# A change to a kernel

A Trainium2 kernel in Tile. Each change is traced through the code before it is run; then its result is given, and at the end why.

## The inputs

From the reference program:

~~~python
D_MODEL = 1024
BATCH = 1
SEQ = 512
DEPTH = 1
MIX_WIDTH = D_MODEL
GMLP_WIDTH = MIX_WIDTH // 2
RWKV_WIDTH = MIX_WIDTH - GMLP_WIDTH
HEAD_DIM = 64
GMLP_HEADS = GMLP_WIDTH // HEAD_DIM
RWKV_HEADS = RWKV_WIDTH // HEAD_DIM
CHUNK = 128
DECAY_LORA = 32
ICLR_LORA = 32
GATE_LORA = 96
RWKV_PROJ = 3 * RWKV_WIDTH + DECAY_LORA + ICLR_LORA + GATE_LORA
IN_WIDTH = 2 * GMLP_WIDTH + RWKV_PROJ
N_GROUPS = 4
EXPERTS_PER_GROUP = 8
N_EXPERTS = N_GROUPS * EXPERTS_PER_GROUP
TOP_K = 2
EXPERT_HIDDEN = 512
MOE_BLOCK = 128
RMS_EPS = 1e-6
LN_EPS = 1e-5
GN_EPS = 64e-5
DEPTH_2 = 2
PLE_DIM = 256
N_EVEN = (DEPTH_2 + 1) // 2
N_ODD = DEPTH_2 // 2
SSD_HEADS = 16
SSD_HEAD_DIM = 64
SSD_INNER = SSD_HEADS * SSD_HEAD_DIM
SSD_GROUPS = 2
SSD_HPG = SSD_HEADS // SSD_GROUPS
SSD_STATE = 128
SSD_CONV = 4
SSD_CHUNK = 128
SSD_XBC = SSD_INNER + 2 * SSD_GROUPS * SSD_STATE
SC_DIM = 1024
SC_CONV = 3
MIX_IN = SSD_INNER + SSD_XBC + SSD_HEADS + 3 * SC_DIM
MIX_OUT = SSD_INNER + SC_DIM
def setup_inputs(seed=0):
    out = dict(first_inputs(seed))
    for name, value in second_inputs(seed + 1).items():
        if name != "x":
            out[name + "_2"] = value
    return out
def setup_inputs(seed=0):
    import zlib
    import numpy as np
    out = dict(_drawn_inputs(seed))
    spreads = {}
    factors = {'ada_b': 4.974,
     'norm1_g': 3.462,
     'gmlp_ln_w': 7.621,
     'gmlp_ln_b': 29.05,
     'gmlp_bs': 3.46,
     'rwkv_w2': 6.962,
     'rwkv_a0': 2.727,
     'rwkv_k_k': 26.138,
     'rwkv_k_a': 5.449,
     'rwkv_gn_w': 27.071,
     'rwkv_gn_b': 46.335,
     'norm2_g': 3.524,
     'router_group_b': 8.0,
     'router_expert_b': 22.628,
     'ssd_conv_b_2': 8.0,
     'ssd_d_2': 4.399,
     'ssd_norm_w_2': 29.595,
     'b_qkv_2': 8.0,
     'attn_sinks_2': 8.0,
     'b_o_2': 5.052,
     'b_ple_gate_2': 8.0}
    for name, (base, spread) in spreads.items():
        noise = np.random.default_rng([zlib.crc32(name.encode()), seed]).standard_normal(out[name].shape)
        drawn = base * np.exp(spread * noise) if base else spread * noise
        out[name] = jnp.asarray(drawn.astype(out[name].dtype))
    for name, factor in factors.items():
        out[name] = (out[name] * factor).astype(out[name].dtype)
    return out
~~~

## The kernel

This version passes the check below. Parts that the changes do not touch are left out, as marked.

~~~python
import math
from contextlib import ExitStack
from itertools import zip_longest
import numpy as np
import concourse.bass as bass
import concourse.tile as tile
from concourse import mybir
F32 = mybir.dt.float32
F32R = mybir.dt.float32r
BF16 = mybir.dt.bfloat16
I32 = mybir.dt.int32
U32 = mybir.dt.uint32
AF = mybir.ActivationFunctionType
OP = mybir.AluOpType
AX = mybir.AxisListType
PSUM = bass.MemoryType.PSUM
T = 512
WT = 1024
D = 1024
DC = D // 128
E05 = math.exp(-0.5)
ALPHA = 4.0 ** 0.25
PV = {}
_pv_n = 0
def _pv(name, cols):
    global _pv_n
    PV[name] = (_pv_n, cols)
    _pv_n += cols
# ... lines 29 to 36 left out
NPV = _pv_n
_zr = 1024
WIN_GROUPS = [np.arange(_zr + 1536, _zr + 1664), np.arange(_zr + 1568, _zr + 1696)]
# ... lines 40 to 43 left out
WIN_HEAD = [((0, 1), range(4)), ((2, 3), range(4)), ((4,), range(8)), ((0, 1), range(4, 8)), ((2, 3), range(4, 8))]
WOUT_A = 6
def k_split(n, kk=8):
    return [min(WT // n, kk - k) for k in range(0, kk, WT // n)]
def pack_cols(w, groups):
    out = []
    for g in groups:
        k = 0
        for kt in k_split(len(g), w.shape[0] // 128):
            out.append(w[k * 128:(k + kt) * 128][:, g].reshape(kt, 128, len(g)).transpose(1, 0, 2).reshape(128, -1))
            k += kt
    return np.concatenate(out, axis=1)
CONST = {}
def _const_array(which):
    p = np.arange(128)[:, None]
    q = np.arange(128)[None, :]
    ph, q64 = p % 64, np.arange(64)[None, :]
    row = lambda v: np.broadcast_to(np.asarray(v, np.float32)[None, :], (128, len(v)))
    if which == "c0":
        parts = [("ident", (p == q)), ("ones", np.ones((128, 128))), ("su", (p <= q))]
# ... lines 64 to 74 left out
    elif which == "c2":
        parts = [
            ("before", (p < q)),
            ("io128", row(np.arange(128))),
            ("io16", row(np.arange(16))),
            ("io32", row(np.arange(32))),
            ("io4b", row(np.arange(4) - 4)),
            ("io8b", row(np.arange(8) - 8)),
            ("tok", np.arange(4)[None, :] * 128 + p),
        ]
# ... lines 85 to 92 left out
CONSTS = {n: _const_array(n) for n in ("c0", "c1", "c2", "c3")}
QPERM = np.concatenate([np.arange(64 * h, 64 * h + 64) for c_ in range(2) for i_ in range(4)
# ... lines 95 to 98 left out
    def pv(v):
        return np.asarray(v).reshape(-1, 128).T
# ... lines 101 to 148 left out
class Core:
    def __init__(self, tc, ctx, A):
        self.tc, self.nc, self.A, self.ctx = tc, tc.nc, A, ctx
        nc = self.nc
        pool = lambda **k: ctx.enter_context(tc.tile_pool(**k))
        self.cp = pool(name="cp", bufs=1)
        self.psx = None
        self.pvt = self.cp.tile([128, NPV], F32, name="pvt")
        nc.sync.dma_start(self.pvt, A["pv"])
        self.cst = {}
        self.const("c0", self.cp)
    def const(self, n, pool):
        self.cst[n] = pool.tile([128, CONSTS[n].shape[1]], F32, name="cst_" + n)
        self.nc.sync.dma_start(self.cst[n], self.A[n])
    def c(self, n):
        w, o, m = CONST[n]
        return self.cst[w][:, o:o + m]
    def pv(self, n, i=None):
        o, m = PV[n]
        return self.pvt[:, o:o + m] if i is None else self.pvt[:, o + i:o + i + 1]
    def open_x(self):
        self.xs = ExitStack()
        self.xp = self.xs.enter_context(self.tc.tile_pool(name="xp", bufs=1, side="right", reuse_waits="tile"))
        self.x = self.xp.tile([128, DC, T], F32, name="x")
    def close_x(self):
        self.xs.close()
    def banks(self, **n):
        if self.psx:
            self.psx.close()
        self.psx = ExitStack()
        self.ctx.push(self.psx)
        self.psp = {k: self.psx.enter_context(self.tc.tile_pool(name="ps_" + k, bufs=v, space=PSUM))
                    for k, v in n.items()}
    def weights(self, es, raw, hi, lo):
        self.raw, self.hip, self.lop = ([es.enter_context(self.tc.tile_pool(name=n, bufs=b, reuse_waits="tile"))]
                                        for n, b in (("raw", raw), ("hip", hi), ("lop", lo)))
    def mm(self):
        return self.psp["mm"].tile([128, T], F32, name="mm")
    def aux(self, tag="aux"):
        return self.psp[tag].tile([128, T], F32, name=tag)
    def wtile(self, pools, dt, name):
        return pools[0].tile([128, WT], dt, name=name)
    def load(self, src, kt, n):
        r = self.wtile(self.raw, F32, "raw")
        self.nc.sync.dma_start(r[:, :kt * n].rearrange("p (k n) -> p k n", k=kt), src)
        return r, kt, n
    def conv(self, r, kt, n):
        nc = self.nc
        m = kt * n
        hi, lo = self.wtile(self.hip, F32R, "whi"), self.wtile(self.lop, F32R, "wlo")
        nc.scalar.activation(hi[:, :m], r[:, :m], AF.Copy)
        nc.vector.tensor_tensor(lo[:, :m], r[:, :m], hi[:, :m], op=OP.subtract)
        return [(hi[:, i * n:(i + 1) * n], lo[:, i * n:(i + 1) * n]) for i in range(kt)]
    def prep(self, src, kt, n):
        return self.conv(*self.load(src, kt, n))
    def prep_cols(self, w, c0, n, k0=0, kn=None):
        kn = kn or w.shape[0] // 128
        per = WT // n
        out = []
        k = k0
        while k < k0 + kn:
            kt = min(per, k0 + kn - k)
            out += self.prep(w[k * 128:(k + kt) * 128, c0:c0 + n].rearrange("(k p) n -> p k n", p=128), kt, n)
            k += kt
        return out
    def mm3(self, ps, w, xh, xl, start, stop):
        nc = self.nc
        h, l = w
        nc.tensor.matmul(ps, h, xh, start=start, stop=False)
        nc.tensor.matmul(ps, h, xl, start=False, stop=False)
        nc.tensor.matmul(ps, l, xh, start=False, stop=stop)
    def split(self, src, xh, xl):
        self.nc.scalar.activation(xh, src, AF.Copy)
        self.nc.vector.tensor_tensor(xl, src, xh, op=OP.subtract)
    def linear(self, ws, x, evac, k_outer=False):
        n = ws[0][0].shape[1]
        nm = n // 128
        K = len(ws)
# ... lines 227 to 234 left out
        else:
            for m in range(nm):
# ... lines 237 to 239 left out
                evac(m, ps)
    def rsqrt(self, v, r0, tmp=None):
        nc = self.nc
        nc.scalar.activation(r0, v, AF.Abs_reciprocal_sqrt)
        if tmp is None:
            nc.vector.tensor_tensor(v, v, r0, op=OP.mult)
            nc.vector.scalar_tensor_tensor(v, v, -0.5, r0, op0=OP.mult, op1=OP.mult)
        else:
            nc.scalar.activation(tmp, r0, AF.Square)
            nc.vector.scalar_tensor_tensor(v, v, -0.5, tmp, op0=OP.mult, op1=OP.mult)
        nc.vector.scalar_tensor_tensor(r0, v, 1.5, r0, op0=OP.add, op1=OP.mult)
        return r0
class Weave:
    HOP = 0.15
    def __init__(self):
        self.now, self.done, self.tasks, self.beats, self.free = 0.0, set(), [], [], dict(v=0.0, a=0.0)
    def add(self, name, gen, after=(), pace=None, lead=0.0):
        self.tasks.append(dict(name=name, gen=gen, after=set(after), ready=None, pace=pace, lead=lead))
    def beat(self, gen, start, period):
        self.beats.append([start, period, gen])
    def then(self, ops):
        at = self.now
        for op in ops.split():
            at = max(at + self.HOP, self.free[op[0]]) + float(op[1:])
            self.free[op[0]] = at
        return at + self.HOP if ops else at
# ... lines 266 to 277 left out
                    t["ready"] = self.now
            t = min(can, key=lambda t: t["ready"] - (t["lead"] if t["ready"] <= self.now else 0.0))
            self.now = max(self.now, t["ready"])
            r = next(t["gen"], None)
            if r is None:
                self.tasks.remove(t)
                self.done.add(t["name"])
            elif isinstance(r, str):
                t["after"].add(r)
            else:
                self.now += r[0]
                t["ready"] = t["ready"] + t["pace"] if t["pace"] else self.then(r[1])
                if len(r) > 2:
                    self.then(r[2])
    def end(self):
        for b in self.beats:
            for _ in b[2] or ():
                pass
def rms(K, t, xs, out):
    nc, c = K.nc, K.c
    ss = K.aux()
    for k in range(DC):
        sq = t(k % 2)
        nc.scalar.activation(sq, xs[k], AF.Square)
        nc.tensor.matmul(ss, c("ones"), sq, start=(k == 0), stop=(k == DC - 1))
    v = t(2)
    nc.vector.tensor_scalar(v, ss, 1.0 / D, 1e-6, op0=OP.mult, op1=OP.add)
    r = K.rsqrt(v, t(3), t(0))
    for k in range(DC):
        nc.vector.tensor_tensor(out(k), xs[k], r, op=OP.mult)
def first(K, dbg):
    tc, nc, A = K.tc, K.nc, K.A
    K.banks(mm=2, aux=2, inv=1, ix=1, it=1, seq=1)
    es = ExitStack()
    K.weights(es, 3, 3, 3)
    pool = lambda **k: es.enter_context(tc.tile_pool(**k))
    act = pool(name="act", bufs=8)
    er = ExitStack()
    rw = er.enter_context(tc.tile_pool(name="rw", bufs=1))
    rw2 = er.enter_context(tc.tile_pool(name="rw2", bufs=3))
    rt_ = ExitStack()
    rt = rt_.enter_context(tc.tile_pool(name="rt", bufs=2))
    t = lambda n: rt.tile([128, T], F32, name="s_" + n, bufs=2)
    pvt = K.pvt
    K.const("c1", rw)
    c, pv = K.c, K.pv
    xin = []
    for h in range(2):
        for i in range(4):
            k = 4 * h + i
            xt = act.tile([128, T], F32, name="xl")
            nc.sync.dma_start(xt, A["xT"][128 * k:128 * k + 128, :])
            xin.append(xt)
    mod = K.cp.tile([128, 48], F32, name="mod")
    def ada_half(f):
        acc = rw.tile([128, 512], F32, name="acc")
        pr = K.aux("seq")
        for k in range(8):
            r1, r2 = t(("cs", "kk")[k % 2]), t(("sg", "a")[k % 2])
            for r, o in ((r1, 512 * f), (r2, 1024 + 512 * f)):
                nc.sync.dma_start(r, A["ada_w"][k * 128:(k + 1) * 128, o:o + 512])
            if k == 0:
                nc.vector.tensor_scalar(acc, r1, pv("c", 0), None, op0=OP.mult)
            else:
                nc.vector.scalar_tensor_tensor(acc, r1, pv("c", k), acc, op0=OP.mult, op1=OP.add)
            nc.tensor.matmul(pr[:1], pv("c", k), r2, start=(k == 0), stop=(k == 7))
            yield
        row = t("e1")
        nc.scalar.activation(row[:1], pr[:1], AF.Copy)
        pm = K.aux()
        for i in range(4):
            nc.tensor.matmul(pm[:, i:i + 1], acc[:, i * 128:(i + 1) * 128], c("ones")[:, :1], start=True, stop=True)
        for i in range(4):
            nc.tensor.matmul(pm[:, 4 + i:5 + i], row[:1, i * 128:(i + 1) * 128], c("ones")[:1, :1],
                             start=True, stop=True)
        nc.vector.tensor_tensor(mod[:, :16].rearrange("p (m f i) -> p m f i", m=2, f=2)[:, :, f],
                                pm[:, :8].rearrange("p (m i) -> p m i", m=2),
                                pv("ada_b")[:, :16].rearrange("p (m f i) -> p m f i", m=2, f=2)[:, :, f], op=OP.add)
    def ada_steps(c0, n):
        acc = rw.tile([128, n], F32, name="acc")
        for k in range(8):
            r, _, _ = K.load(A["ada_w"][k * 128:(k + 1) * 128, None, c0:c0 + n], 1, n)
            if k == 0:
                nc.vector.tensor_scalar(acc, r[:, :n], pv("c", 0), None, op0=OP.mult)
            else:
                nc.vector.scalar_tensor_tensor(acc, r[:, :n], pv("c", k), acc, op0=OP.mult, op1=OP.add)
            yield 0, 0
        ps = K.aux()
        m = n // 128
        for i in range(m):
            nc.tensor.matmul(ps[:, i:i + 1], acc[:, i * 128:(i + 1) * 128], c("ones")[:, :1], start=True, stop=True)
        o = c0 // 128
        nc.vector.tensor_tensor(mod[:, o:o + m], ps[:, :m], pv("ada_b")[:, o:o + m], op=OP.add)
    h = []
    def modulate(f):
        G = K.cp.tile([128, 4], F32, name=f"nG{f}")
        nc.vector.scalar_tensor_tensor(G, mod[:, 8 + 4 * f:12 + 4 * f], 1.0, pv("norm1_g")[:, 4 * f:4 * f + 4],
                                       op0=OP.add, op1=OP.mult)
        for i in range(4):
            k = 4 * f + i
            xn = nt_(k % 2)
            if k % 2:
                nc.scalar.activation(xn, xin[k], AF.Identity, scale=G[:, i:i + 1], bias=mod[:, k:k + 1])
            else:
                nc.vector.tensor_scalar(xn, xin[k], G[:, i:i + 1], mod[:, k:k + 1], op0=OP.mult, op1=OP.add)
            xh = act.tile([128, T], F32R, name="xh")
            xl = act.tile([128, T], F32R, name="xl")
            K.split(xn, xh, xl)
            h.append((xh, xl))
    nt_ = lambda i: t(("bt", "dm", "kt", "e1")[i])
    rms(K, nt_, xin, lambda k: xin[k])
    for _ in ada_half(0):
        pass
    off = [0]
    for g in WIN_GROUPS:
        off.append(off[-1] + len(g) * 8)
    def win_head(i):
        return K.prep(A["w_in"][:, i * WT:(i + 1) * WT].rearrange("p (k n) -> p k n", k=8), 8, 128)
    def win(g):
        n = len(WIN_GROUPS[g])
        ws, o = [], off[g]
        for kt in k_split(n):
            ws += K.prep(A["w_in"][:, o:o + kt * n].rearrange("p (k n) -> p k n", k=kt), kt, n)
            o += kt * n
        return ws
    def wout(m):
        if m < 8:
            o = m * WOUT_A * 128
            return K.prep(A["w_out_a"][:, o:o + WOUT_A * 128].rearrange("p (k n) -> p k n", k=WOUT_A), WOUT_A, 128)
        m -= 8
        return K.prep(A["w_out_b"][m * 128:(m + 1) * 128, None, :], 1, 1024)
# ... lines 409 to 411 left out
    AHEAD = 2
    def take():
        while todo and len(made) < AHEAD + 1:
            made.append(todo.pop(0)())
        return made.pop(0)
    omm = rw.tile([128, 14], F32, name="omm")
    o = PV["mu_l0"][0]
    nc.vector.tensor_scalar(omm, pvt[:, o:o + 14], -1.0, 1.0, op0=OP.mult, op1=OP.add)
    oka = rw.tile([128, 4], F32, name="oka")
    nc.vector.tensor_scalar(oka, pv("k_a"), -1.0, 1.0, op0=OP.mult, op1=OP.add)
    def shift(ps, out, name, i):
        col = PV[name][0] + i
        nc.scalar.activation(out, ps, AF.Copy, scale=omm[:, col - o:col - o + 1])
        nc.vector.scalar_tensor_tensor(out[:, 1:], ps[:, :T - 1], pvt[:, col:col + 1], out[:, 1:],
                                       op0=OP.mult, op1=OP.add)
    wa2 = rw.tile([64, 512], F32, name="wa2")
    nc.gpsimd.dma_start(wa2, A["wa2"])
    g2 = rw.tile([128, 512], F32, name="g2")
    nc.gpsimd.memset(g2[:32], 0.0)
    nc.gpsimd.dma_start(g2[32:], A["g2"])
    lx = rw.tile([128, T], F32, name="lx")
    lg = rw.tile([128, T], F32, name="lg")
    heads = [K.mm(), K.mm(), K.aux("inv"), K.aux("ix"), K.aux("it")]
    def head(ms, f, tiles):
        for i in range(4):
            for m in ms:
                w = tiles[m][i] if m < 4 else tiles[m][4 * f + i]
                K.mm3(heads[m], w, *h[4 * f + i], start=(f + i == 0), stop=(f + i == 4))
                yield
# ... lines 441 to 452 left out
    tiles = [t0[:4], t0[4:], t1[:4], t1[4:], tv]
# ... lines 454 to 459 left out
    Z = {}
    yT = {}
    keep = lambda n: rw2.tile([128, T], F32, name="q_" + n)
    for _ in head((2, 3, 4), 1, tiles):
        pass
    for m in range(3):
        Z[0, m] = rt.tile([128, T], F32, name="z_" + "rkv"[m])
        shift(heads[2 + m], Z[0, m], ("mu_r", "mu_k", "mu_v")[m], 0)
    def lin_pair(j):
        for m in range(3):
            ws = take()
            ps = K.mm()
            for k in range(8):
                K.mm3(ps, ws[k], *h[k], start=(k == 0), stop=(k == 7))
                if k < 7:
                    yield (0.64, "", "a0.95 v1.13") if k == 0 else (0.64, "")
            o = rt.tile([128, T], F32, name="z_" + "rkv"[m])
            shift(ps, o, ("mu_r", "mu_k", "mu_v")[m], j)
            Z[j, m] = o
            yield (0.64, "", "a0.57 v0.66") if m < 2 else (0.64, "a0.57 v0.66")
    c8 = lambda t: t.rearrange("p (c t) -> p c t", t=64)
    HS = (slice(0, 64), slice(64, 128))
    CC = [slice(i * 64, (i + 1) * 64) for i in range(8)]
    mb = lambda n, w=8: c(n)[:, None, :].to_broadcast([128, w, 64])
    ST = {}
    def prod(l, r, same=False, bank="aux"):
        ps = K.aux(bank)
        for cc in CC:
            for s in HS:
                nc.tensor.matmul(ps[s, cc], l[s, cc], r[s] if same else r[s, cc], start=True, stop=True)
        return ps
    def tok(src, o):
        ps = K.aux()
        for cc in CC:
            for s in HS:
                nc.tensor.matmul(ps[s, cc], src[s, cc], c("i64")[s], start=True, stop=True)
        nc.scalar.activation(o, ps, AF.Copy)
        return o
    def rwkv_a(j):
# ... lines 499 to 502 left out
        sg = t("sg")
        nc.scalar.activation(sg, ps, AF.Sigmoid, bias=pv("w0", j))
        yield 0.43, "", "a1.85"
        ps = K.aux()
        nc.tensor.matmul(ps, wa2[32:64, js], lx[32:64], start=True, stop=True)
        a = t("a")
        nc.scalar.activation(a, ps, AF.Sigmoid, bias=pv("a0", j))
        kk = t("kk")
        nc.vector.tensor_scalar(kk, k, pv("k_k", j), None, op0=OP.mult)
# ... lines 512 to 515 left out
        nc.vector.tensor_tensor_scan(cs, c("cstart"), sg, 0.0, op0=OP.mult, op1=OP.add)
        dm = t("dm")
        nc.vector.tensor_tensor(c8(dm), c8(cs), c8(cs)[:, :, 31:32].to_broadcast([128, 8, 64]), op=OP.subtract)
        fc = rw2.tile([128, 8], F32, name="q_fc")
        nc.vector.tensor_tensor(fc[:, :7, None], c8(dm)[:, :7, 63:64], c8(cs)[:, 1:, 31:32], op=OP.add)
        nc.vector.tensor_tensor(sg, dm, sg, op=OP.subtract)
        ps = K.aux()
        nc.tensor.matmul(ps, c("bd"), sq, start=True, stop=True)
        nc.vector.tensor_scalar(sq, ps, 1e-24, None, op0=OP.max)
        yield 0.85, "v0.6 v0.6 v0.1 v0.6 v0.6"
        bt = t("bt")
        ri = K.rsqrt(sq, t("e1"), bt)
        e1 = t("cs")
        nc.scalar.activation(e1, dm, AF.Exp, scale=-E05)
        nc.scalar.activation(dm, dm, AF.Exp, scale=E05)
        nc.scalar.activation(sg, sg, AF.Exp, scale=-E05)
        nc.scalar.activation(fc[:, :7], fc[:, :7], AF.Exp, scale=-E05)
        e1i, ep = dm, sg
        art = rw2.tile([128, 8, 2, 64], F32, name="q_art")
        nc.vector.tensor_tensor(kk, kk, ri, op=OP.mult)
        nc.vector.tensor_tensor(bt, kk, a, op=OP.mult)
        nc.vector.tensor_tensor(art[:, :, 1, :], c8(r), c8(e1), op=OP.mult)
        nc.vector.tensor_tensor(bt, bt, e1i, op=OP.mult)
        nc.vector.scalar_tensor_tensor(art[:, :, 0, :], c8(kk), -1.0, c8(ep), op0=OP.mult, op1=OP.mult)
# ... lines 540 to 542 left out
        nt = rw.tile([128, T], F32, name="s_nt", bufs=2)
# ... lines 544 to 558 left out
        ST[j] = dict(nt=nt)
        nc.scalar.activation(a, a, AF.Identity, scale=pv("k_a", j), bias=oka[:, j:j + 1])
        k2 = a
        nc.vector.tensor_tensor(k2, k, a, op=OP.mult)
# ... lines 563 to 568 left out
        yield 1.28, "a0.7 v0.6 v0.6", "v0.66 a0.5"
        ktt = tok(kt, t("dm"))
        yield 1.28, "", "a0.5"
        aak, ark = t("cs"), t("e1")
        yield from within(kt, aak, ark)
        ps = K.aux()
# ... lines 575 to 578 left out
        S = keep("S")
        nc.scalar.activation(S, prod(ktt, vt), AF.Copy)
        yield 1.28, "", "a0.5"
        U, y1 = keep("U"), rw2.tile([128, T], F32, name="q_y1", bufs=4)
# ... lines 583 to 587 left out
    def part(t, sz, w=None):
        n = t.shape[1]
        if w is None:
            return t.rearrange("p (c b s) -> p c b s", c=8, s=sz)
        if n == 64:
            return t.rearrange("p (b u s) -> p b u s", u=2, s=sz)[:, :, w, :]
        return t.rearrange("p (c b u s) -> p c b u s", c=8, u=2, s=sz)[:, :, :, w, :]
    def rwkv_inv(j):
        nt = ST[j]["nt"]
        X, XT = rw.tile([128, T], F32, name="s_X"), keep("XT")
# ... lines 598 to 603 left out
        def halves(l, r, sz, w, bank):
            ps = K.aux(bank)
            rh = part(r, sz, w)
            for ch in range(8):
                for s in HS:
                    nc.tensor.matmul(ps[s, ch * 32:(ch + 1) * 32], l[s, CC[ch]], rh[s, ch], start=True, stop=True)
            return part(ps[:, :256], sz)
        for sz in (2, 4, 8, 16, 32):
            P = rw.tile([128, T], F32, name="s_P")
# ... lines 613 to 652 left out
    def rwkv_out(j):
# ... lines 654 to 656 left out
        py = K.aux()
# ... lines 658 to 666 left out
        nc.vector.tensor_tensor(y, py, y, op=OP.add)
# ... lines 668 to 671 left out
        sq = rw.tile([128, T], F32, name="o_sq")
# ... lines 673 to 676 left out
        ri = K.rsqrt(sq, rw.tile([128, T], F32, name="o_ri"))
# ... lines 678 to 685 left out
    def gmlp_v(q):
        wv = take()
        for b in range(4):
# ... lines 689 to 698 left out
            if q == 0:
                vn.append(rw.tile([128, 512], F32, name="vn", bufs=4))
# ... lines 701 to 704 left out
            st = rw2.tile([128, 6], F32, name="gst")
            nc.vector.bn_stats(st, v)
            ag = rw2.tile([128, 2], F32, name="gag")
            nc.vector.bn_aggr(ag, st)
            sd = rw2.tile([128, 1], F32, name="gsd")
            nc.vector.tensor_scalar(sd, ag[:, 1:2], 1e-5, None, op0=OP.add)
            rs = K.rsqrt(sd, rw2.tile([128, 1], F32, name="grs"))
            nc.vector.tensor_scalar(v, v, ag[:, 0:1], rs, op0=OP.subtract, op1=OP.mult)
    gm = []
    def gmlp_u():
        lnr = [t("dm"), t("e1")]
        r_ = A["ln_rows"]
        for i in range(2):
# ... lines 718 to 732 left out
        for m in range(4):
# ... lines 734 to 741 left out
            for b in range(4):
                for s in range(2):
                    nc.tensor.matmul(pm[s * 64:(s + 1) * 64, b * 128:(b + 1) * 128],
                                     vn[b][:, (2 * m + s) * 64:(2 * m + s + 1) * 64],
                                     wsT[m // 2][:, (2 * (m % 2) + s) * 128:(2 * (m % 2) + s + 1) * 128],
                                     start=True, stop=True)
            g = t(("dm", "e1")[m // 2])
            nc.vector.tensor_tensor(g.rearrange("p (b t) -> p b t", b=4), pm.rearrange("p (b t) -> p b t", b=4),
                                    bst[:, None, m * 128:(m + 1) * 128].to_broadcast([128, 4, 128]), op=OP.add)
# ... lines 751 to 755 left out
    def fin(i, y):
        xh = act.tile([128, T], F32R, name="xh")
        xl = act.tile([128, T], F32R, name="xl")
        K.split(y, xh, xl)
        yT[i] = (xh, xl)
    def add_x(m, ps):
        nc.vector.scalar_tensor_tensor(K.x[:, m, :], ps, mod[:, 16 + m:17 + m], K.x[:, m, :], op0=OP.mult, op1=OP.add)
    def out_a():
        for m in range(8):
            ws = take()
            ps = K.mm()
            for k in range(WOUT_A):
                K.mm3(ps, ws[k], *yT[k], start=(k == 0), stop=(k == WOUT_A - 1))
                yield (0.64, "", "a0.95 v1.13") if k == 0 else (0.64, "")
            add_x(m, ps)
# ... lines 771 to 773 left out
        after = [DENSE[i - 1] for i in [DENSE.index(n)] if i] + dict(L2=["A0"], L3=["A1"], u=["A3"]).get(n, [])
# ... lines 775 to 785 left out
    K.open_x()
    for k in range(DC):
        nc.sync.dma_start(K.x[:, k, :], A["xT"][128 * k:128 * k + 128, :])
    w.run("O1")
# ... lines 790 to 797 left out
    K.banks(mm=4, aux=4)
    K.ss = K.aux()
    sqs = []
    def square():
        nc.tensor.matmul(K.ss, c("ones"), sqs[0], start=(len(done) == 0), stop=(len(done) == 7))
        done.append(sqs.pop(0))
    done = []
    for m in range(8):
# ... lines 806 to 812 left out
        sqs.append(rw.tile([128, T], F32, name="o_sq" if m % 2 else "o_ri"))
        nc.scalar.activation(sqs[-1], K.x[:, m, :], AF.Square)
    square()
    square()
    K.mod = mod
    er.close()
    if dbg:
        dbg(K, locals())
    es.close()
DENSE = ["L1", "L2", "v0", "L3", "v1", "u"]
LEAD = dict(A=2.0, I=0.0, Q=6.0, O=0.0)
PACE = dict(L1=2.0, L2=1.6, v0=2.0, L3=2.0, v1=1.6, u=1.4, out=0.8)
BIG = 1.0e6
SLOTS = 2 * T
BLK = 96
MORE = 10
def moe(K, dbg):
    tc, nc, A = K.tc, K.nc, K.A
    c, pv, mod = K.c, K.pv, K.mod
    ET = mybir.EngineType
    K.mid = K.ctx.enter_context(tc.tile_pool(name="mid", bufs=1))
    es = ExitStack()
    K.weights(es, 6, 7, 7)
    pool = lambda **k: es.enter_context(tc.tile_pool(reuse_waits="tile", **k))
    mo = pool(name="mo", bufs=1)
    mo2 = pool(name="mo2", bufs=2)
    xsort = mo.tile([128, DC, SLOTS + BLK], F32, name="xsort")
# ... lines 840 to 843 left out
    rwt = mo.tile([128, DC, 36], F32, name="rwt")
    nc.gpsimd.dma_start(rwt, A["rw"].rearrange("(k p) n -> p k n", p=128))
    rbt = mo.tile([128, 1], F32, name="rbt")
    nc.gpsimd.dma_start(rbt[:36], A["rb"])
    one16, bef16 = mo.tile([128, 128], BF16, name="one16"), mo.tile([128, 128], BF16, name="bef16")
# ... lines 849 to 851 left out
    def weights(name, e):
        src = A["moe_" + name][e]
        if len(src.shape) == 3:
            src = src.rearrange("o k n -> (o k) n")
        src = src.rearrange("(p k) n -> p k n", p=128)
        kt = WT // src.shape[2]
        hs = []
        for k in range(0, src.shape[1], kt):
            hs += K.prep(src[:, k:k + kt, :], kt, src.shape[2])
        return hs
    raw0 = [K.load(gate0[:, k:k + 2, :], 2, 512) for k in range(0, 8, 2)]
    er = ExitStack()
    rt = er.enter_context(tc.tile_pool(name="rt", bufs=1, reuse_waits="tile"))
    h2 = rt.tile([128, DC, T], F32, name="h2")
    ps_l = K.mm()
    v = rt.tile([128, T], F32, name="n0")
    nc.vector.tensor_scalar(v, K.ss, 1.0 / D, 1e-6, op0=OP.mult, op1=OP.add)
    r = K.rsqrt(v, rt.tile([128, T], F32, name="n1"), rt.tile([128, T], F32, name="n2"))
    G = mo.tile([128, DC], F32, name="nG")
    nc.vector.scalar_tensor_tensor(G, mod[:, 32:40], 1.0, pv("norm2_g"), op0=OP.add, op1=OP.mult)
    for k in range(DC):
        hk = h2[:, k, :]
        nc.vector.scalar_tensor_tensor(hk, K.x[:, k, :], G[:, k:k + 1], r, op0=OP.mult, op1=OP.mult)
        nc.scalar.activation(hk, hk, AF.Identity, bias=mod[:, 24 + k:25 + k])
        nc.tensor.matmul(ps_l[:36], rwt[:, k, :], hk, start=(k == 0), stop=(k == DC - 1))
    LT = rt.tile([36, T], F32, name="LT")
    nc.scalar.activation(LT, ps_l[:36], AF.Identity, bias=rbt[:36])
    ps_l = K.mm()
    for b in range(4):
        nc.tensor.transpose(ps_l[:, b * 36:(b + 1) * 36], LT[:, b * 128:(b + 1) * 128], c("ident")[:36, :36])
    L = rt.tile([128, 4, 36], F32, name="L")
    nc.vector.tensor_copy(L.rearrange("p b n -> p (b n)"), ps_l[:, :144])
    for b in range(4):
        ht = rt.tile([128, D], F32, name="ht", bufs=2)
# ... lines 886 to 892 left out
    def sm(shape, dt=F32, p=None):
        n[0] += 1
        return (p or rt).tile([128] + shape, dt, name=f"r{n[0]}")
    V = nc.vector
    io = lambda name, m: c(name)[:, None, :].to_broadcast([128, 4, m])
    bc = lambda a, m: a[:, :, None].to_broadcast([128, 4, m])
    def first_max(x, m, iob):
        mx, eq, mn, oh = sm([4]), sm([4, m]), sm([4]), sm([4, m])
        V.tensor_reduce(mx, x, axis=AX.X, op=OP.max)
        V.tensor_tensor(eq, x, bc(mx, m), op=OP.is_equal)
        V.tensor_tensor(eq, eq, io(iob, m), op=OP.mult)
        V.tensor_reduce(mn, eq, axis=AX.X, op=OP.min)
        V.tensor_tensor(oh, io(iob, m), bc(mn, m), op=OP.is_equal)
        return mx, oh
# ... lines 907 to 909 left out
    ge, gs, gp = sm([4, 4]), sm([4]), sm([4])
    V.tensor_tensor(ge, gl, bc(gm, 4), op=OP.subtract)
    nc.scalar.activation(ge, ge, AF.Exp)
    V.tensor_reduce(gs, ge, axis=AX.X, op=OP.add)
# ... lines 914 to 921 left out
    e2, den, wt = sm([4]), sm([4]), sm([2, 4])
    V.tensor_tensor(e2, m2, m1, op=OP.subtract)
    nc.scalar.activation(e2, e2, AF.Exp)
    V.tensor_scalar(den, e2, 1.0, None, op0=OP.add)
# ... lines 926 to 929 left out
    E = [E2[:, 0], E2[:, 1]]
# ... lines 931 to 946 left out
    V.tensor_tensor_scan(st, cnt, zero32, 0.0, op0=OP.add, op1=OP.add)
    V.tensor_tensor(st, st, cnt, op=OP.subtract)
    sti = sm([32], I32, p=mo)
    V.tensor_copy(sti, st)
# ... lines 951 to 963 left out
    for i in range(2):
        B = sm([4, 8])
        V.tensor_tensor(B, c("io16")[:, None, :8].to_broadcast([128, 4, 8]), bc(pbf[:, i, :], 8), op=OP.is_equal)
        V.tensor_tensor(B, B, bc(c("tok"), 8), op=OP.mult)
        for b in range(4):
            R = rt.tile([128, 128], F32, name="R", bufs=3)
# ... lines 970 to 982 left out
    for i in range(2):
        for b in range(4):
            R = rt.tile([128, 128], F32, name="R", bufs=3)
            V.tensor_scalar(R[:, :BLK], c("io128")[:, :BLK], rank[:, i, b:b + 1], None, op0=OP.is_equal)
            B = rt.tile([128, 64], F32, name="B2", bufs=3)
# ... lines 988 to 990 left out
    def rows_of(ps, m, mk):
        f, yi, w = mk("f", [m]), mk("yi", [m], I32), mk("w", [m])
        f, yi, w, ps = f[:BLK], yi[:BLK], w[:BLK], ps[:BLK]
        V.tensor_scalar(f, ps[:, :m], 0.5, BIG, op0=OP.is_lt, op1=OP.mult)
        V.tensor_tensor(f, f, ps[:, :m], op=OP.add)
        V.tensor_scalar(yi, f, -1.0, None, op0=OP.add)
        V.tensor_copy(w, ps[:, m:2 * m])
        return yi, w
# ... lines 999 to 1002 left out
    x0 = [mo.tile([128, DC, BLK], F32R, name=n_) for n_ in ("x0h", "x0l")]
    for s in range(8):
# ... lines 1005 to 1008 left out
        for q in range(2):
# ... lines 1010 to 1014 left out
            if s == 0:
                K.split(ps[:, :, :BLK], x0[0][:, 4 * q:4 * q + 4, :], x0[1][:, 4 * q:4 * q + 4, :])
            (nc.scalar.copy if q else V.tensor_copy)(o, ps)
    K.ple = tc.dram_tile([2, D, T], F32, name="ple")
    for i in range(2):
        p = rt.tile([128, 2, T], F32, name="p")
        nc.sync.dma_start(p, A["pT"][i].rearrange("(k p) t -> p k t", p=128))
        ph, pl = rt.tile([128, 2, T], F32R, name="ph"), rt.tile([128, 2, T], F32R, name="pl")
        K.split(p, ph, pl)
        wp = [K.prep(A["w_ple"][i][k * 128:(k + 1) * 128, None, :], 1, D)[0] for k in range(2)]
        for m in range(8):
# ... lines 1026 to 1029 left out
            o = rt.tile([128, T], F32, name="po", bufs=2)
# ... lines 1031 to 1036 left out
    V.tensor_tensor_scan(qe, nx, zero32, 0.0, op0=OP.add, op1=OP.add)
    V.tensor_tensor(qs, qe, nx, op=OP.subtract)
    nxi = sm([1], I32, p=mo)
    V.tensor_copy(nxi, qe[:, 31:32])
# ... lines 1041 to 1043 left out
    E = E32
    er.close()
    wk = pool(name="wk", bufs=2)
    def lin(ps, xh, xl, ww, n0=0):
        for k in range(len(ww)):
            wh, wl = ww[k]
            wh, wl = wh[:, n0:n0 + 512], wl[:, n0:n0 + 512]
            nc.tensor.matmul(ps, xh[:, k, :], wh, start=(k == 0), stop=False)
            nc.tensor.matmul(ps, xl[:, k, :], wh, start=False, stop=False)
            nc.tensor.matmul(ps, xh[:, k, :], wl, start=False, stop=(k == len(ww) - 1))
    def gated(e, start, wg=None):
        if start is None:
            xh, xl = x0
        else:
            xh = wk.tile([128, DC, BLK], F32R, name="exh")
            xl = wk.tile([128, DC, BLK], F32R, name="exl")
            K.split(xsort[:, :, bass.ds(start, BLK)], xh, xl)
        pg, pu = K.mm()[:BLK], K.mm()[:BLK]
        lin(pg, xh, xl, wg or weights("gate", e))
        g = wk.tile([BLK, 512], F32, name="eg")
# ... lines 1064 to 1067 left out
    def turned(g):
        gv = g.rearrange("p (f k) -> p k f", k=4)
        pt = K.aux()
        for k in range(4):
            nc.tensor.transpose(pt[:, k * BLK:(k + 1) * BLK], gv[:, k, :], c("ident")[:BLK, :BLK])
        hh = wk.tile([128, 4, BLK], F32R, name="ehh")
        hl = wk.tile([128, 4, BLK], F32R, name="ehl")
        K.split(pt[:, :4 * BLK].rearrange("p (k t) -> p k t", k=4), hh, hl)
        return hh, hl
    def down(e, hh, hl, yi, w):
        wd = weights("down", e)
        y = wk.tile([BLK, D], F32, name="ey")
        for q in range(2):
            pd = K.aux()[:BLK]
            lin(pd, hh, hl, wd, q * 512)
            nc.scalar.activation(y[:, q * 512:(q + 1) * 512], pd, AF.Copy, scale=w)
        nc.gpsimd.indirect_dma_start(out=yd, out_offset=bass.IndirectOffsetOnAxis(ap=yi, axis=0),
                                     in_=y, in_offset=None, bounds_check=2 * T - 1, oob_is_err=False)
    def overflow(total):
        eo = ExitStack()
        ov = eo.enter_context(tc.tile_pool(name="ov", bufs=1))
        om = lambda n, shape, dt=F32: ov.tile([128] + shape, dt, name="o_" + n)
# ... lines 1090 to 1096 left out
        V.tensor_tensor(lt_, q3, b3(qs), op=OP.is_ge)
        V.tensor_tensor(ge, lt_, ge, op=OP.subtract)
        V.tensor_tensor(t8, q3, b3(qs), op=OP.subtract)
        V.tensor_scalar(t8, t8, 1.0, float(BLK), op0=OP.add, op1=OP.mult)
        V.tensor_tensor(t8, t8, b3(st), op=OP.add)
# ... lines 1102 to 1120 left out
        for i in range(2):
            for b in range(4):
                R, B = om("R", [BLK]), om("B", [32])
# ... lines 1124 to 1164 left out
    K.r = K.xp.tile([128, T], F32, name="r3")
    for b in range(4):
# ... lines 1167 to 1169 left out
        for q in range(2):
# ... lines 1171 to 1174 left out
            for i in range(4):
                k = 4 * q + i
                V.scalar_tensor_tensor(K.x[:, k, bs], ps[:, i * 128:(i + 1) * 128], mod[:, 40 + k:41 + k],
                                       K.x[:, k, bs], op0=OP.mult, op1=OP.add)
            sq = wk.tile([128, 4, 128], F32, name="eg")
# ... lines 1180 to 1182 left out
        v = wk.tile([128, 128], F32, name="cv")
        V.tensor_scalar(v, ss[:, bs], 1.0 / D, 1e-6, op0=OP.mult, op1=OP.add)
        K.rsqrt(v, K.r[:, bs])
    es.close()
HALVES = (slice(0, T // 2), slice(T // 2, T))
class LayerNorm:
    def __init__(self, K, t):
        self.K, self.t = K, t
        self.s, self.q = t("s"), t("q")
        self.n = [0, 0]
    def add(self, x, half=None):
# ... lines 1194 to 1206 left out
    def finish(self, half):
        K, nc = self.K, self.K.nc
# ... lines 1209 to 1212 left out
        m, v = self.s[:, sl], self.q[:, sl]
        nc.scalar.activation(m, p1[:, sl], AF.Copy, scale=1.0 / D)
        sq = self.t("sq")[:, sl]
        nc.scalar.activation(sq, p1[:, sl], AF.Square, scale=1.0 / D)
        nc.vector.scalar_tensor_tensor(v, p2[:, sl], 1.0 / D, sq, op0=OP.mult, op1=OP.subtract)
        nc.vector.tensor_scalar(v, v, 0.0, 1e-5, op0=OP.max, op1=OP.add)
        self.m, self.r = m, K.rsqrt(v, self.t("r")[:, sl], sq)
    def apply(self, x, half, g, b, xh, xl):
        nc = self.K.nc
        sl = HALVES[half]
        x, xh, xl = x[:, sl], xh[:, sl], xl[:, sl]
        nc.vector.tensor_tensor(x, x, self.m, op=OP.subtract)
        nc.vector.tensor_tensor(x, x, self.r, op=OP.mult)
        nc.vector.tensor_scalar(x, x, g, b, op0=OP.mult, op1=OP.add)
        self.K.split(x, xh, xl)
def second(K, out, dbg=None):
    tc, nc, A = K.tc, K.nc, K.A
# ... lines 1230 to 1232 left out
    rows = K.mid.tile([128, 304], F32, name="rows2")
    r_ = A["rows2"]
    nc.gpsimd.dma_start(rows, bass.AP(tensor=r_.tensor, offset=r_.offset, ap=[[0, 128], [1, 304]]))
    dtb, alog, snk, bv = rows[:, 0:16], rows[:, 16:32], rows[:, 32:48], rows[:, 48:304]
    chunks = lambda: [K.x[:, k, :] for k in range(DC)]
    act = es.enter_context(tc.tile_pool(name="act", bufs=16, reuse_waits="tile"))
    pair = lambda: (act.tile([128, T], F32R, name="xh"), act.tile([128, T], F32R, name="xl"))
    eb = ExitStack()
    fp = eb.enter_context(tc.tile_pool(name="fn", bufs=1, reuse_waits="tile"))
    xs_ = chunks()
    x3 = []
    for k in range(DC):
        V.scalar_tensor_tensor(xs_[k], xs_[k], pv("final_g", k), K.r, op0=OP.mult, op1=OP.mult)
        xh, xl = pair()
        K.split(xs_[k], xh, xl)
        x3.append((xh, xl))
    xd = tc.dram_tile([D, T], F32, name="xd")
    for k in range(DC):
        nc.scalar.dma_start(xd[k * 128:(k + 1) * 128, :], xs_[k])
    eb.close()
    K.close_x()
    eb = ExitStack()
    sp = eb.enter_context(tc.tile_pool(name="ssd", bufs=1, reuse_waits="tile"))
    sp2 = eb.enter_context(tc.tile_pool(name="ssd2", bufs=2, reuse_waits="tile"))
    t1 = lambda n, m=T: sp.tile([128, m], F32, name="s_" + n)
    t2 = lambda n, m=T: sp2.tile([128, m], F32, name="s2_" + n)
    def group(c0, n=256):
        return K.prep_cols(A["w_mix"], c0, n)
    xf, Bf, Cf = [None] * 8, [None] * 2, [None] * 2
    def ev_conv(m):
        def ev(i, ps):
            j = m + i
            o = sp.tile([128, T], F32, name=f"s_xbc{j}")
            tmp = t2("cv")
            nc.scalar.activation(tmp, ps, AF.Identity, scale=pv("conv3", j), bias=pv("conv_b", j))
            for d in (1, 2, 3):
                V.scalar_tensor_tensor(tmp[:, d:], ps[:, :T - d], pv(f"conv{3 - d}", j), tmp[:, d:],
# ... lines 1270 to 1282 left out
    wdh, wdl = sp.tile([128, 128], F32R, name="wdh"), sp.tile([128, 128], F32R, name="wdl")
    K.split(wdr, wdh, wdl)
    ps = K.mm()
    for k in range(DC):
        ks = slice(k * 16, k * 16 + 16)
        K.mm3(ps[:16], (wdh[:, ks], wdl[:, ks]), *x3[k], start=(k == 0), stop=(k == DC - 1))
    dtT = t1("ar")
    nc.scalar.activation(dtT[:16], ps[:16], AF.Copy)
# ... lines 1291 to 1293 left out
    u = sp.tile([128, 4, 16], F32, name="d_u")
    V.tensor_tensor(u, ps[:, :64].rearrange("p (b h) -> p b h", b=4), dtb[:, None, :].to_broadcast([128, 4, 16]), op=OP.add)
    sm = lambda n: sp.tile([128, 4, 16], F32, name="d_" + n)
    fl = lambda t: t.rearrange("p b h -> p (b h)")
    y, z, w = sm("y"), sm("z"), sm("w")
    nc.scalar.activation(y, u, AF.Abs)
    nc.scalar.activation(y, y, AF.Exp, scale=-1.0)
    V.tensor_scalar(z, y, 2.0, None, op0=OP.add)
    V.reciprocal(z, z)
# ... lines 1303 to 1322 left out
    dec, dtd = sm("dec"), sm("dtd")
    V.tensor_tensor(fl(dtd), ps[:, :64], fl(acs), op=OP.subtract)
    nc.scalar.activation(fl(dec), ps[:, :64], AF.Exp)
    nc.scalar.activation(dtd, dtd, AF.Exp)
# ... lines 1327 to 1336 left out
    def short(i0):
        wb, wc, wh = (group(2560 + o + i0 * 128) for o in (0, 1024, 2048))
        for i in range(2):
# ... lines 1340 to 1347 left out
            o = t1("so")
            nc.scalar.activation(o, a, AF.Copy, scale=pv("sc2", j))
            for d in (1, 2):
                V.scalar_tensor_tensor(o[:, d:], a[:, :T - d], pv(f"sc{2 - d}", j), o[:, d:], op0=OP.mult, op1=OP.add)
# ... lines 1352 to 1357 left out
    def ssd(b, g):
# ... lines 1359 to 1371 left out
        row = sp.tile([128, 8, 128], F32, name="s2_row")
        nc.scalar.dma_start(row, bass.AP(tensor=ard.tensor, offset=ard.offset + (b * 16 + g * 8) * 128,
                                         ap=[[0, 128], [128, 8], [1, 128]]))
        M = sp.tile([128, 8, 128], F32, name="s2_M")
# ... lines 1376 to 1383 left out
        py = K.aux()
# ... lines 1385 to 1415 left out
        def ev(i, ps, m0):
            m = m0 + i
            sg = t2("cv")
            nc.scalar.activation(sg, ps, AF.Silu)
            V.tensor_tensor(xf[m], xf[m], sg, op=OP.mult)
            sq = t2("cv")
            nc.scalar.activation(sq, xf[m], AF.Square)
            if "a" not in acc:
                acc["a"] = t1("v")
                V.tensor_copy(acc["a"], sq)
            else:
                V.tensor_tensor(acc["a"], acc["a"], sq, op=OP.add)
# ... lines 1428 to 1443 left out
    lp = es.enter_context(tc.tile_pool(name="lp", bufs=1, reuse_waits="tile"))
    lp2 = es.enter_context(tc.tile_pool(name="lp2", bufs=2, reuse_waits="tile"))
    lt = lambda n: lp.tile([128, T], F32, name="l_" + n)
    lt2 = lambda n: lp2.tile([128, T], F32, name="l2_" + n)
    def cols(ws, m):
        return [(a[:, m * 128:(m + 1) * 128], b[:, m * 128:(m + 1) * 128]) for a, b in ws]
    def residual(ws, ys, m0, ln=None, scale=ALPHA, bias=None, k_outer=False):
        K.linear(ws, ys, lambda i, ps: add_to(m0 + i, ps, None, ln, scale, bias), k_outer)
    def add_to(m, ps, half, ln, scale, bias):
        sl = slice(0, T) if half is None else HALVES[half]
        x, ps = K.x[:, m, sl], ps[:, sl]
        if bias is not None:
            nc.scalar.activation(x, x, AF.Identity, scale=scale, bias=pv(bias, m))
            V.tensor_tensor(x, x, ps, op=OP.add)
        elif scale == 1.0:
            V.tensor_tensor(x, x, ps, op=OP.add)
        else:
            V.scalar_tensor_tensor(x, x, scale, ps, op0=OP.mult, op1=OP.add)
        if ln:
            ln.add(K.x[:, m, :], half)
    def residual_norm(wss, ys, m0, ln, g, b, i, scale=ALPHA, bias=None):
        ws = [cols(w, j) for w in wss for j in range(2)]
        xs = [pair() for _ in range(DC)]
# ... lines 1467 to 1475 left out
        return xs
    def linear_halves(ws, xs):
        ps = [K.mm() for _ in ws]
        for hs in HALVES:
            for k in range(DC):
                for p, w in zip(ps, ws):
                    K.mm3(p[:, hs], w[k], xs[k][0][:, hs], xs[k][1][:, hs], start=(k == 0), stop=(k == DC - 1))
        return ps
    def ffn_ple(i, xs, last):
        wg, wu, wd = A["w_ffn_gate"][i], A["w_ffn_up"][i], A["w_ffn_down"][i]
        ln = LayerNorm(K, lt)
# ... lines 1487 to 1491 left out
                def ev(j, ps):
                    pp[j] = ps
                def fin(j):
                    sg, h = lt2("sg"), lt2("h")
                    nc.scalar.activation(sg, pp["g", j], AF.Silu)
                    V.tensor_tensor(h, sg, pp["u", j], op=OP.mult)
                    hid.append(pair())
                    K.split(h, *hid[-1])
# ... lines 1500 to 1514 left out
        xs = residual_norm([down(2), down(3)], hid, 4, ln, "lnf_g", "lnf_b", i, scale=1.0)
# ... lines 1516 to 1539 left out
    xs = residual_norm([wo(3)], ysc + ysd, 6, ln, "lnm_g", "lnm_b", 0)
    xs = ffn_ple(0, xs, False)
    eq = ExitStack()
    ap = eq.enter_context(tc.tile_pool(name="at", bufs=1, reuse_waits="tile"))
    ap2 = eq.enter_context(tc.tile_pool(name="at2", bufs=2, reuse_waits="tile"))
    K.const("c3", ap)
    K.banks(mm=2, sc=2, pt=2, po=2)
    q = ap.tile([128, DC, T], F32, name="q")
    kk = ap.tile([128, 2, T], F32, name="kk")
    vv = ap.tile([128, 4, 256], F32, name="vv")
# ... lines 1550 to 1563 left out
    def attend(kc, b):
# ... lines 1565 to 1569 left out
        for s in range(2):
            hs = slice(s * 64, s * 64 + 64)
            for i0 in (0, 2):
# ... lines 1573 to 1577 left out
                P = lt2("sg").rearrange("p (i n) -> p i n", i=2)
                m = ap2.tile([128, 2], F32, name="pm")
# ... lines 1580 to 1583 left out
                nm, es_, sm_ = (ap2.tile([128, 2], F32, name=n_) for n_ in ("pn", "pe", "ps"))
# ... lines 1585 to 1599 left out
                PT = lt2("h")
# ... lines 1601 to 1612 left out
    def queries(kc):
        for g in range(2):
            m0 = kc * 4 + 2 * g
            K.linear(K.prep_cols(A["w_qkv"], m0 * 128, 256), xs,
                     lambda m, ps: nc.scalar.activation(q[:, m0 + m, :], ps, AF.Identity, bias=pv("b_q", m0 + m)))
    os_ = []
    def attended(kc):
        for b in range(4):
            attend(kc, b)
        for m in range(4 * kc, 4 * kc + 4):
            os_.append(pair())
            K.split(q[:, m, :], *os_[-1])
# ... lines 1625 to 1630 left out
    K.banks(mm=4, aux=4)
    ln = LayerNorm(K, lt)
    xs = residual_norm([K.prep_cols(A["w_o"], cg * 256, 256, 4, 4) for cg in range(4)], os_[4:], 0, ln,
                       "lnm_g", "lnm_b", 1, scale=1.0)
# ... lines 1635 to 1638 left out
def model(tc, A, out):
    with ExitStack() as ctx:
        K = Core(tc, ctx, A)
        first(K, None)
        moe(K, None)
        second(K, out)
def kernel(**inputs):
# ... lines 1646 to 1649 left out
    for name, a in lay_out(inputs).items():
        arrays[f"in_{name}_dram"] = a
        A[name] = nc.dram_tensor(f"in_{name}_dram", a.shape, mybir.dt.from_np(a.dtype), kind="ExternalInput").ap()
    out = nc.dram_tensor("out_0_dram", (D, T), F32, kind="ExternalOutput").ap()
# ... lines 1654 to 1658 left out
~~~

## The check

Each version is built for the chip and then run in the instruction-level simulator with its race detector on. The run must end, and the outputs must be finite and agree with the reference within bounds. A version can fail by a data race, a semaphore race, a deadlock, NaN or inf, wrong values, a read of memory that it has not written, or a refusal by the build. The simulator fills memory that was never written with NaN and refuses most reads of bytes that still belong to an earlier tile. Tile gives a tile its slot at its first write; tiles of one tag take their slots in the order in which the code first writes them, while other ready work may be reordered; a deadlock over slots is found when the kernel is built.

## Change 1, to the kernel above

~~~diff
--- before.py
+++ after.py
@@ -293,7 +293,7 @@
         for b in self.beats:
             for _ in b[2] or ():
                 pass
-def rms(K, t, xs, out):
+def rms(K, t, xs):
     nc, c = K.nc, K.c
     ss = K.aux()
     for k in range(DC):
@@ -302,9 +302,7 @@
         nc.tensor.matmul(ss, c("ones"), sq, start=(k == 0), stop=(k == DC - 1))
     v = t(2)
     nc.vector.tensor_scalar(v, ss, 1.0 / D, 1e-6, op0=OP.mult, op1=OP.add)
-    r = K.rsqrt(v, t(3), t(0))
-    for k in range(DC):
-        nc.vector.tensor_tensor(out(k), xs[k], r, op=OP.mult)
+    return K.rsqrt(v, t(3), t(0))
 def first(K, dbg):
     tc, nc, A = K.tc, K.nc, K.A
     K.banks(mm=2, aux=2, inv=1, ix=1, it=1, seq=1)
@@ -342,7 +340,7 @@
                 nc.vector.scalar_tensor_tensor(acc, r1, pv("c", k), acc, op0=OP.mult, op1=OP.add)
             nc.tensor.matmul(pr[:1], pv("c", k), r2, start=(k == 0), stop=(k == 7))
             yield
-        row = t("e1")
+        row = t("dm")
         nc.scalar.activation(row[:1], pr[:1], AF.Copy)
         pm = K.aux()
         for i in range(4):
@@ -375,17 +373,15 @@
                                        op0=OP.add, op1=OP.mult)
         for i in range(4):
             k = 4 * f + i
-            xn = nt_(k % 2)
-            if k % 2:
-                nc.scalar.activation(xn, xin[k], AF.Identity, scale=G[:, i:i + 1], bias=mod[:, k:k + 1])
-            else:
-                nc.vector.tensor_scalar(xn, xin[k], G[:, i:i + 1], mod[:, k:k + 1], op0=OP.mult, op1=OP.add)
+            x, sk = nt_(k % 2), mod[:, k:k + 1]
+            nc.vector.scalar_tensor_tensor(x, xin[k], G[:, i:i + 1], rinv, op0=OP.mult, op1=OP.mult)
             xh = act.tile([128, T], F32R, name="xh")
             xl = act.tile([128, T], F32R, name="xl")
-            K.split(xn, xh, xl)
+            nc.scalar.activation(xh, x, AF.Identity, bias=sk)
+            nc.vector.scalar_tensor_tensor(xl, x, sk, xh, op0=OP.add, op1=OP.subtract)
             h.append((xh, xl))
     nt_ = lambda i: t(("bt", "dm", "kt", "e1")[i])
-    rms(K, nt_, xin, lambda k: xin[k])
+    rinv = rms(K, nt_, xin)
     for _ in ada_half(0):
         pass
     off = [0]
~~~

### Trace

1. The diff, hunk by hunk.
 - `def rms(K, t, xs)`: the `out` parameter goes.
 - End of `rms`: the eight in-place writes `tensor_tensor(out(k), xs[k], r)` go, and the function returns the tile from `K.rsqrt(v, t(3), t(0))`, tag `s_e1` of pool `rt`.
 - `ada_half`: `row` moves from tag `s_e1` to tag `s_dm`.
 - `modulate`: one DVE op forms `x` from `xin[k]`, `G` and `rinv`. ACT Identity with a bias writes `xh`, and DVE add/subtract writes `xl`. Tags are `s_bt`, `s_dm`, `xh`, `xl`.
 - The call becomes `rinv = rms(K, nt_, xin)`.

2. Signature. The printed caller is the one in `first`. `moe` computes its own norm from `K.ss`, and `second` uses `K.r` and `LayerNorm`. No printed line passes four arguments any more. `rinv` is a local of `first`, assigned after `modulate` is defined, so the question is whether any call comes earlier. `modulate` needs `mod`, which `ada_half(0)` writes after the `rms` call, and also `nt_`, defined just above that call. The actual calls to `modulate` fall in lines left out, but they cannot sensibly precede `ada_half(0)`.

3. What `rms` returns. With `tmp` given, `rsqrt` runs `r0 = Abs_reciprocal_sqrt(v)`, `tmp = r0²`, `v = v*-0.5*tmp`, `r0 = (v+1.5)*r0`, then `return r0`. Here `r0` is `t(3)`, which is `s_e1`. It is `[128, T]` F32 in SBUF, fully written before it is returned. The ones-matmul gives every partition the sum over all 1024 channels, so `rinv` is the same token-wise factor as before.

4. Lifetime of `rinv`: could tag `s_e1` reuse its slot before `modulate(1)`, or deadlock on it? `t` has `bufs=2`.
 - First `s_e1` write: `rinv`, one slot.
 - Old code then had `row` of half 0 and `row` of half 1 in the same tag. Kept that way, `row` of half 1 would need `rinv`'s slot. That slot is released only after `modulate(1)`, which needs `mod` from that `row`: a cycle.
 - The diff moves `row` to `s_dm`, so both `row` tiles leave the tag.
 - Next printed users are in `rwkv_a`: `K.rsqrt(sq, t("e1"), bt)` takes the second slot, and `aak, ark = t("cs"), t("e1")` would take `rinv`'s slot. `rwkv_a` works on `Z[0, m]`, produced by `shift(heads[2 + m], ...)` after `head((2, 3, 4), 1, tiles)`. That reads `h[4..7]`, which are appended by `modulate(1)`.
 `rinv`'s last reader is therefore upstream of those tiles, and the release arrives without a cycle.

5. Tag `s_dm`, two slots, walked in code order. In `rms`, `sq = t(k % 2)` uses `s_dm` at k = 1, 3, 5, 7; each is read by one matmul and released. Then `row` of half 0 is written by ACT from `pr[:1]` and read by four matmuls into `pm`. `modulate(0)` takes `s_dm` at k = 1 and k = 3. `row` of half 1 then needs the slot of an earlier tile, such as half 0's `row` or the k = 1 `x`. The readers of that `x` are the Identity and the add/subtract at k = 1, neither of which depends on half 1. Then k = 5 and k = 7 follow; k = 5 can wait for k = 3's tile and k = 7 for `row` of half 1, whose matmuls precede the `mod` write. Could `ada_half(1)` be interleaved with `modulate(0)` or with `head`? That driver is left out; but `row` is first written only after all eight trips, and every holder of `s_dm` finishes on operands already available. No wait points forward.

6. Does `row[:1]` in `s_dm` have the right shape? `t` always gives `[128, T]` with T = 512. ACT writes one partition, and the matmuls read `row[:1, i*128:(i+1)*128]` for i = 0..3, columns 0 to 511. All bytes read were written.

7. Tag `xl` is shared by `xin` and the `xl` outputs: `xt = act.tile(..., name="xl")` eight times with `bufs=8`, so the tag is full when `modulate(0)` starts. At k = 0, `xl` needs a slot. Does a surviving reader of `xin[0]` come after the write of `xl`? Readers are now Square in `rms` and `scalar_tensor_tensor(x, xin[k], ...)`. The second comes before the `xl` write, and `xl` reads `x`, `sk` and `xh`, not `xin[k]`. So `xin[0]` is released, `xl` of k = 0 takes its slot; at k = 3 likewise, and k = 7 takes the last one. `xin[4..7]` stay unnormalised until `modulate(1)`, which now expects raw input. `K.x` is loaded afresh from `A["xT"]`, so the printed residual does not use `xin`.

8. Removed writes: the in-place normalisation carried write-after-read ordering against the Squares on `xin`. With no writer after the DMA, only DMA-to-reader ordering remains, and Tile derives that from the read in each instruction. `rinv` was read once by each removed op; now each of the eight modulations reads it, also tracked.

9. Values. Old: `(xin*r)*G + s`. New: `(xin*G)*rinv + s`, the same up to fp32 rounding. `xh` is Identity of `x` plus bias, rounded to F32R on write. `xl` is `(x + sk) - xh`, computed from the same `x` and bias. The Trainium skill's ScalarE page gives `func(scale * in + bias)` with fp32 internals, and VectorE also computes in fp32. `xh + xl` therefore reconstructs the sum at the old accuracy. Operand order check: op0 is add with `sk`, op1 is subtract with `xh`, giving `x + sk - xh`, not its negative; the same operand convention appears in `acc`'s mult/add.

10. Legality. `G[:, i:i+1]` and `sk = mod[:, k:k+1]` are `[128, 1]` F32 per-partition operands. All inputs are SBUF and start at partition 0, so the VectorE page's quadrant condition is not triggered. F32R as second DVE input and F32R as DVE output both occur in `split`; here the instruction is `scalar_tensor_tensor`, elementwise with no accumulator. ACT Identity with a pointer bias is used in `moe`; an F32R output from ACT occurs in `split`. `mod[:, k:k+1]` for k = 0..3 is written by `ada_half(0)` (f = 0, m = 0), and `G` reads columns 8..11; f = 1 gives 4..7 and 12..15, matching `modulate(1)`.

11. PSUM and space. `ss` in `aux` is read once by `tensor_scalar`, as before. No tag is added: `s_e1` and `s_dm` already exist at `[128, T]` with two slots each, so the space is unchanged.

12. Weighing. No fault was followed to a failure. The riskiest new access is the long-lived read of `rinv` in `modulate(1)`; `row = t("dm")` closes it by leaving `s_e1` with one live tile and a spare slot. What remains is unseen driver code using `s_e1` between the halves. The forecast is that the version passes.

Verdict before the run: it passes the check (chance of passing: 90 in 100).

### Result

The version passed the check.

## Why change 1 passed

A near version deadlocked:

~~~text
DeadlockException: Deadlock detected!
Tile xl_259 (needed by I-261, InstTensorScalarPtr from kernel.py::381) is waiting for a slot of tag 'xl' (without tag= or offset=, a tile's tag is its name) of pool 'act' (bufs=8); all of that tag's slots are held by xl_103, xl_105, xl_107, xl_109, xl_111, xl_113, xl_115, xl_117.
Tile whi_251 (needed by I-253, InstActivation from kernel.py::199) is waiting for a slot of tag 'whi' (without tag= or offset=, a tile's tag is its name) of pool 'hip' (bufs=3); all of that tag's slots are held by whi_233, whi_239, whi_245.
[cut]
~~~

From that version to this one:

~~~diff
--- before.py
+++ after.py
@@ -374,6 +374,6 @@
         for i in range(4):
             k = 4 * f + i
-            x, sk = xin[k], mod[:, k:k + 1]
-            nc.vector.scalar_tensor_tensor(x, x, G[:, i:i + 1], rinv, op0=OP.mult, op1=OP.mult)
+            x, sk = nt_(k % 2), mod[:, k:k + 1]
+            nc.vector.scalar_tensor_tensor(x, xin[k], G[:, i:i + 1], rinv, op0=OP.mult, op1=OP.mult)
             xh = act.tile([128, T], F32R, name="xh")
             xl = act.tile([128, T], F32R, name="xl")
~~~

The fragile place is the tag `xl` of pool `act`, opened with `bufs=8`. The eight input tiles `xt` are given `name="xl"`, so they fill every slot, and the first residual tile of `modulate` must wait until an input tile is released. By the stated rule of the check, a tile takes its slot at its first write; a release waits for all of a tile's accessors.

Here `scalar_tensor_tensor(x, xin[k], ...)` writes into `x = nt_(k % 2)`, a scratch tile of pool `rt`. It is the last printed reader of `xin[k]`. The write of `xl` reads `x`, `sk` and `xh`, so `xin[k]` is free by then and `xl` takes its slot.

The near version set `x = xin[k]`. Its `xl` write then read the very tile whose slot it needed. The message shows this: `xl_259`, needed by I-261, waits while `xl_103` to `xl_117`, eight tiles, hold all slots. The wait on `whi_251` is likely a consequence: the weight tiles are held for matmuls that need `h`. The earlier kernel was protected in the same way, by `xn = nt_(k % 2)` and `K.split(xn, xh, xl)`. That deadlock is found at build, so no program would reach a chip.

The trace in hindsight. The forecast was right. Step 7 decided it: it asked whether `xin[0]` is read after the `xl` write begins and closed that with the operands of `xl`, which is the near version's fault.

Step 4 is false in "`row` of half 1 would need `rinv`'s slot": with two slots, the `row` of half 0 is released after its four matmuls, and the message describes a wait only when all slots are held. Step 12 repeats this by crediting `row = t("dm")`; the line that matters is `x, sk = nt_(k % 2), mod[:, k:k + 1]`. A version with `row` left in `s_e1` is not run.

Step 8 is false in "only DMA-to-reader ordering remains": `xl` reuses the slot, so its write must also follow the readers.

Steps 2 and 5 rested on left-out driver lines; the pass settles their doubt for the simulator.

To carry over. When a change lets a new tile be computed from an older tile of the same full tag, check that the instruction making the first write of the new tile does not itself read the tile whose slot it needs.
